# A change to a kernel

A Trainium2 kernel in raw Bass. Each change is traced through the code before it is run; then its result is given, and at the end why.

## The inputs

From the reference program:

~~~python
D_MODEL = 1024
BATCH = 1
SEQ = 512
DEPTH = 2
N_MIXERS = 2
EPS = 1e-6
LRU_WIDTH = 1280
LRU_BLOCKS = 10
LRU_BLOCK_W = LRU_WIDTH // LRU_BLOCKS
LRU_CONV = 4
LRU_C = 8.0
N_HEADS = 16
HEAD_DIM = 64
N_KV = 4
GROUP = N_HEADS // N_KV
N_BRANCH = 3
CMP_BLOCK = 32
CMP_STRIDE = 16
CMP_HIDDEN = 256
SEL_BLOCK = 64
N_SELECT = 8
WINDOW = 512
Q_BLOCK = 64
FORCED_BONUS = 1e4
NEG = -1e30
Q_COLS = N_HEADS * HEAD_DIM
KV_COLS = 2 * N_KV * HEAD_DIM
NSA_IN = Q_COLS + N_BRANCH * KV_COLS + N_BRANCH * N_HEADS
D_FF = 3072
FFN_CONV = 3
GRID_W = 64
Q_BLOCK_2 = 128
N_BRANCHES = 4
BRANCH_WIDTH = 256
A_Q_HEADS = 4
A_KV_HEADS = 2
A_HEAD_DIM = 64
ROPE_THETA = 10000.0
SSM_HEADS = 4
SSM_HEAD_DIM = 64
SSM_GROUPS = 2
SSM_STATE = 128
SSM_CONV = 5
SSM_CHUNK = 128
DIFF_HEADS = 4
DIFF_QK_DIM = 32
DIFF_V_DIM = 64
REL_BUCKETS = 32
REL_MAX_DIST = 128
SGU_GROUPS = 4
SGU_GROUP_DIM = 64
SGU_CHUNK = 128
N_EXPERTS = 16
EC_CAPACITY = 2
D_FF_EXPERT = 1024
PLE_DIM = 256
IN_WIDTH = sum(IN_SIZES)
def setup_inputs(seed=0):
    out = dict(first_inputs(seed))
    for name, value in second_inputs(seed + 1).items():
        if name != "x":
            out[name + "_2"] = value
    return out
def setup_inputs(seed=0):
    import zlib
    import numpy as np
    out = dict(_drawn_inputs(seed))
    spreads = {}
    factors = {'nsa_cmp_b1': 4.101,
     'g_qnorm_2': 8.0,
     'g_knorm_2': 8.0,
     'conv_b_2': 2.722,
     'd_skip_2': 4.017,
     'lambda_q2_2': 3.868,
     'lambda_k2_2': 5.006,
     'g_sgu_2': 2.762,
     'b_spatial_2': 2.82,
     'g_ple_2': 4.461}
    for name, (base, spread) in spreads.items():
        noise = np.random.default_rng([zlib.crc32(name.encode()), seed]).standard_normal(out[name].shape)
        drawn = base * np.exp(spread * noise) if base else spread * noise
        out[name] = __import__('jax').numpy.asarray(drawn.astype(out[name].dtype))
    for name, factor in factors.items():
        out[name] = (out[name] * factor).astype(out[name].dtype)
    return out
~~~

## The kernel

This version passes the check below. Parts that the changes do not touch are left out, as marked.

~~~python
from contextlib import ExitStack, contextmanager
import numpy as np
import concourse.bass as bass
from concourse import mybir
F32 = mybir.dt.float32
U32 = mybir.dt.uint32
F32R = mybir.dt.float32r
ALU = mybir.AluOpType
ACT = mybir.ActivationFunctionType
X = mybir.AxisListType.X
P = 128
TOK = 512
TT = TOK // P
D = 1024
KD = D // P
# ... lines 16 to 18 left out
LRU_N = LRU_W // P
# ... lines 20 to 24 left out
HEADS, KV, GROUP, HD = 16, 4, 4, 64
CMP, STRIDE, CMP_HID = 32, 16, 256
N_CMP = (TOK - CMP) // STRIDE + 1
SC_W = 32
# ... lines 29 to 33 left out
BUCKETS = 32
EXPERTS = 16
CAP = 2 * TOK // EXPERTS
SLOTS = EXPERTS * CAP
PLE = 256
# ... lines 39 to 45 stand in the diff
        ("lru_g", KD), ("lru_cw", LRU_N * LRU_K), ("lru_cb", LRU_N), ("gb0", LRU_N), ("gb1", LRU_N),
        ("a_param", LRU_N), ("ffn_g", 2 * KD), ("ffn_cw", 2 * FF_N * FF_K), ("ffn_cb", 2 * FF_N),
        ("nsa_g", KD), ("cmp_pos", 2 * CMP), ("cmp_b1", 4), ("mix_g", 2 * KD), ("q_g", 2), ("k_g", 2),
        ("ssm_cw", 2 * 6 * SSM_K), ("ssm_cb", 2 * 6), ("ssm_g", 4), ("diff_g", 2), ("moe_g", 2 * KD),
        ("ple_g", 2 * KD), ("final_g", KD), ("final1_g", KD), ("d_skip", 4), ("dt_bt", 16), ("a_logt", 16), ("lam", 8),
        ("sgu_g", 2 * BW), ("rel_bias", 4),
    ]
    at, out = 0, {}
# ... lines 54 to 61 left out
def const_tables():
    p = np.arange(P)[:, None]
    eye = np.eye(P)
    tables = {
# ... lines 66 to 72 left out
        "place": np.tile(np.arange(1, CAP + 1, dtype=float), (P, 1)),
# ... lines 74 to 100 left out
    at, cols, parts = 0, {}, []
# ... lines 102 to 107 left out
def bucket_table():
    rel = np.arange(-(TOK - 1), TOK)
    half, exact = BUCKETS // 2, BUCKETS // 4
# ... lines 111 to 118 left out
    def __init__(self, source, first, slots, width, ring=None):
# ... lines 120 to 122 left out
        self.before = []
class Steps:
# ... lines 125 to 129 left out
    def wait(self):
        self.eng.wait_ge(self.sem, self.n if self.trip is None else self.trip + self.n)
# ... lines 132 to 143 left out
def build(nc, io):
# ... lines 145 to 149 left out
    def sbuf(name, shape, dt=F32, parts=False):
        if parts:
            with nc.sbuf_tensor(name + "_r", shape, F32R) as same:
                rounded[name] = same
        return whole.enter_context(nc.sbuf_tensor(name, shape, dt))
    XT = sbuf("XT", [P, KD, TOK])
    HT = sbuf("HT", [P, KD, TOK], parts=True)
    RING = sbuf("RING", [P, 8, SLOT_W], parts=True)
    AR = sbuf("AR", [P, 24 * TOK], parts=True)
# ... lines 159 to 165 stand in the diff
    CST = sbuf("CST", [P, n_const], parts=True)
    PAR = sbuf("PAR", [P, n_par])
    G12 = SM[:, 300:300 + KD]
    R4 = SM[:, 308:308 + TT]
    PS = whole.enter_context(nc.psum_tensor("PS", [P, 8, TOK], F32))
    def par(name, i=0, n=1):
        at, _ = pcol[name]
        return PAR[:, bass.ds(at + i, n)]
    def cst(name, a=0, n=None):
        at, w = ccol[name]
        n = w - a if n is None else n
        return CST[:, at + a:at + a + n]
    def ar(chunk, n=1):
        return AR[:, chunk * TOK:(chunk + n) * TOK]
    def wk(chunk, n=1):
        return WK[:, chunk * TOK:(chunk + n) * TOK]
# ... lines 182 to 185 left out
    def bank(b, a=0, n=TOK):
        return PS[:, b, a:a + n]
    filled = [whole.enter_context(nc.semaphore(f"slot{k}_filled")) for k in range(8)]
    fills = [0] * 8
    moe_filled = [whole.enter_context(nc.semaphore(f"expert_slot{k}_filled")) for k in range(MOE_R)]
# ... lines 191 to 213 left out
        last.update(block=None, sems=sems, stack=stack)
# ... lines 215 to 230 left out
    def stage(names):
        names = names.split()
        last["n"] += 1
        if last["block"]:
            if last["stages"] == 1 and last["stack"]:
                next_in_block(last["block"])
            last["stages"] += 1
            sems = [last["own_stack"].enter_context(nc.semaphore(f"st{last['n']}_{n}")) for n in names]
            last["own"].extend(sems)
            yield last["block"], dict(zip(names, sems))
            return
        stack = ExitStack()
        sems = [stack.enter_context(nc.semaphore(f"st{last['n']}_{n}")) for n in names]
        with nc.Block() as block:
            clear_old(block)
            yield block, dict(zip(names, sems))
        free_old()
        last["sems"], last["stack"] = sems, stack
    def slot(w, j):
        return RING[:, w.ring[j], 0:w.width]
    def prefetch(sp, w, upto=None):
# ... lines 252 to 256 left out
    def stream(sp, w, used):
        with sp.Fori(1, w.units // w.slots) as i:
            for j in range(w.slots):
                sp.wait_ge(used, (i - 1) * w.slots + j + 1)
# ... lines 261 to 266 left out
    def split_act(act, s, highs):
        for k in range(KD):
            act.wait_ge(s["normed"], k + 1)
            high_part(highs[k], HT[:, k]).then_inc(s["x_high"], 1)
# ... lines 271 to 278 left out
    def defer_act(act, s, gain, highs, prev, first=0, end=KD):
        for k in range(first, end):
            prev.x_ready(act, k)
            nc.scalar.activation(r(highs[k]), XT[:, k], ACT.Copy, scale=gain(k)).then_inc(s["x_high"], 1)
# ... lines 283 to 323 left out
    def defer_inverse(dve, s, before, between, mean=None):
# ... lines 325 to 334 left out
    def r(ap):
        return bass.AP(tensor=rounded[ap.tensor.name], offset=ap.offset, ap=ap.ap)
    def high_part(out, x):
        return nc.scalar.activation(r(out), x, ACT.Copy)
    def low_part(out, x, high):
        return nc.vector.tensor_tensor(r(out), x, r(high).bitcast(F32), ALU.subtract)
# ... lines 341 to 344 left out
    def split_weights(pool, s, w, high, used, width=None):
        width = w.width if width is None else width
        def trip(i):
            for j in range(w.slots):
# ... lines 349 to 353 left out
                parts = lambda ap: ap.rearrange("p (k m) -> p k m", m=P)
# ... lines 355 to 361 left out
    def weight_high(act, s, w, u, j, trip, high, used, width=None):
# ... lines 363 to 379 left out
    def keep_busy(b, n):
        for _ in range(n):
            nc.tensor.matmul(bank(b, 0, P), cst("ident"), cst("ident"), start=True, stop=True)
# ... lines 383 to 401 left out
    class Output:
# ... lines 403 to 435 left out
        def pe(self, u, i=None, j=None, banks=range(KD), bank_free=None):
            s, w = self.s, self.w
            i, j = (u // w.slots, u % w.slots) if i is None else (i, j)
            final = isinstance(u, int) and u == w.units - 1
# ... lines 440 to 510 left out
    def recurrent():
        with stage("x0 x1 x2 x3 par1 par2 const1 const2 multiplied gates x_copied conv root2 gated dve_step squared paired summed mean "
# ... lines 513 to 637 left out
            def _(act):
# ... lines 639 to 695 left out
                for p in range(LRU_N // 2):
                    final = p + 1 == LRU_N // 2
# ... lines 698 to 726 left out
            def _(dve):
# ... lines 728 to 802 left out
                for p in range(LRU_N // 2):
                    final = p + 1 == LRU_N // 2
# ... lines 805 to 838 left out
    def ffn(l, following, prev):
# ... lines 840 to 845 left out
        with stage("used a_scaled conv gelu gated dve_step padded" + DEFER + OUT) as (block, s):
# ... lines 847 to 859 left out
            def _(pe):
                def pair(i, j, peeled=False):
                    n = i * 2 + j
                    pe.wait_ge(s["w_split"], 2 * n + 1)
                    if not peeled:
                        pe.wait_ge(s["a_scaled"], n - 1)
                    in_unit(w, 2 * j, j, WH, list(zip(XH, XL))).then_inc(s["used"], 1)
                    pe.wait_ge(s["w_split"], 2 * n + 2)
                    if not peeled:
                        pe.wait_ge(s["gated"], n - 1)
                    in_unit(w, 2 * j + 1, 2 + j, WH, list(zip(XH, XL))).then_inc(s["used"], 1)
# ... lines 871 to 967 left out
        return sum(1 if x.bias is None else 2 for x in items[0:n + 1])
# ... lines 969 to 1062 left out
    def block_part(v, n):
        h, q, a, odd = n // 8, n // 4 % 2, n // 2 % 2, n % 2
        rows = slice(64 * q, 64 * q + 64)
        src = ar(8 + 2 * v + h)[rows].rearrange("p (c l o) -> p o l c", l=STRIDE // 2, o=2)
        at, _ = pcol["cmp_pos"]
        first = at + v * CMP + a * STRIDE
# ... lines 1069 to 1199 left out
    with stage("used blocks hidden turned act_in padded k_in v_in k_out v_out hot rows rows_out rows_stored gain") as (block, s):
# ... lines 1201 to 1210 left out
        def _(dve):
# ... lines 1212 to 1223 left out
            for t in range(TT):
                dve.wait_ge(s["v_in"], t + 1)
                rows = slice(SC_W * t, SC_W * (t + 1))
# ... lines 1227 to 1296 left out
    def sparse_attention():
        with stage("scored maxed exped weighed turned copied summed_v o_copied dve_step spread" + OUT) as (block, s):
# ... lines 1299 to 1302 left out
            def place(n):
# ... lines 1304 to 1314 left out
            def _(pe):
                def score(n):
                    c, compressed, t, br = place(n)
                    pair = c // GROUP
# ... lines 1319 to 1343 left out
                def values(n):
                    c, compressed, t, br = place(n)
                    pair = c // GROUP
# ... lines 1347 to 1420 left out
            def _(dve):
# ... lines 1422 to 1440 left out
                def weigh(n):
                    c, compressed, t, br = place(n)
                    dve.wait_ge(s["exped"], counted(n))
                    if compressed:
                        first = 2 * GROUP * (c // GROUP) + c % GROUP
# ... lines 1446 to 1476 left out
        return sp.dma_start(SUM_ROWS[h], bass.AP(tensor=sums_dram.tensor, offset=h * TOK, ap=[[0, P], [12 * TOK, 2], [1, TOK]]))
# ... lines 1478 to 1497 left out
    def mix_project(l, prev):
# ... lines 1499 to 1522 left out
        with stage(sems + DEFER) as (block, s):
# ... lines 1524 to 1630 left out
                        mm = nc.tensor.matmul(bank(6, t * 4 + 2 * c, 2), SQ_KQ[1 + c][:, at], cst("half"), start=False, stop=True,
                                              skip_group_check=True)
# ... lines 1633 to 1667 left out
            def _(act):
# ... lines 1669 to 1673 left out
                def silu(i):
# ... lines 1675 to 1988 left out
    def mixers(l):
# ... lines 1990 to 2035 left out
        with stage("rows2 rows3 bias masked g_in scan_exped weighted y_in") as (block, s):
            @block.sync
            def _(sp):
                for h in (2, 3):
                    load_sums(sp, h).then_inc(s[f"rows{h}"], 16)
                sp.dma_start(BIAS, skewed).then_inc(s["bias"], 16)
                prefetch(sp, branch[l])
                for h in (2, 3):
                    sp.wait_ge(s[f"rows{h}"], 16)
# ... lines 2045 to 2056 left out
            def _(dve):
                for n in range(CUT):
                    scan_dve(dve, s, n)
                    if n in (3, 5):
                        dve.wait_ge(s[f"rows{2 + n // 4}"], 16)
# ... lines 2062 to 2073 left out
        with stage("gated squared summed mean spread inverse root normed o_out dve_step merge_step gates_in gates free o_scaled"
                   + ATT + HEAD_NORM + SPLIT + OUT) as (block, s):
            s = {**scanned, **s}
            out = Output(s, mix_out[l], arc, lambda eng, u: eng.wait_ge(s["merge_step"], 3 * u + 3),
                         [wk(8 + 2 * b, 2) for b in range(2)], [HT[:, 6 + b] for b in range(2)])
            @block.sync
            def _(sp):
# ... lines 2081 to 2088 stand in the diff
                    prefetch(sp, mix_out[l], 3 + j)
                prefetch(sp, mix_out[l])
                load_router(l)(sp)
                for used, slots in AHEAD_SLOTS:
                    if used:
                        sp.wait_ge(s["o_used"], used)
                    for u in slots:
                        moe_load(sp, l, u)
                    if not used:
                        sp.dma_start(PLE_P, io["ple_p"][l]).then_inc(ple_filled, 16)
                        sp.dma_start(PT_, io["pT"][l]).then_inc(ple_filled, 16)
                        moe_load_piece(sp, l, FIRST_PIECES, 0)
# ... lines 2101 to 2112 left out
                        mm = nc.tensor.matmul(bank(5, t * 4 + 2 * c, 2), wk(10 + c)[:, t * P:(t + 1) * P], cst("half"),
                                              start=True, stop=True)
# ... lines 2115 to 2177 left out
            def _(act):
                def x_high(k):
                    high_part(XH[k], XS[k]).then_inc(s["x_high"], 1)
                def square(c):
# ... lines 2182 to 2184 left out
                    nc.scalar.activation(wk(BR + 4 + c), bank(4 + c), ACT.Copy, scale=par("diff_g", l)).then_inc(s["hn_copied"], 1)
                def output(c):
                    act.wait_ge(s["summed_v"], GROUPED + TT * (c + 1))
                    nc.scalar.activation(wk(BR + c), bank(4 + c), ACT.Copy).then_inc(s["o_out"], 1)
# ... lines 2189 to 2234 left out
            def _(dve):
# ... lines 2236 to 2242 left out
                def x_low(n):
                    k = X_ORDER[n]
                    dve.wait_ge(s["x_high"], n + 1)
                    low_part(XS[k], XS[k], XH[k]).then_inc(s["x_low"], 1)
# ... lines 2247 to 2308 left out
                for u in range(2, KD):
                    out.dve(u)
                    if not l and u == 4:
                        for k in range(KD):
                            v.scalar_tensor_tensor(out=XT[:, k], in0=XT[:, k], scalar=par("final1_g", k), in1=R1,
                                                   op0=ALU.mult, op1=ALU.mult).then_inc(s["o_scaled"], 1)
                if not l:
                    dve.wait_ge(s["o_scaled"], KD)
# ... lines 2317 to 2338 stand in the diff
        to, at = [x for x in IN_PIECES[u % MOE_R] if x[1] <= n][-1]
        return to[:, (n - at) * TOK:(n - at + 1) * TOK]
    def moe_load(sp, l, u):
        if u % MOE_R < FIRST_PIECES:
            sp.dma_start(moe_slot(u), io["moe"][l, u]).then_inc(moe_filled[u % MOE_R], 16)
        else:
            for n in range(len(IN_PIECES[u % MOE_R])):
                moe_load_piece(sp, l, u, n)
    def moe_load_piece(sp, l, u, n):
        to, at = IN_PIECES[u % MOE_R][n]
        sp.dma_start(to, io["moe"][l, u][:, at * TOK:at * TOK + to.shape[1]]).then_inc(moe_filled[u % MOE_R], 16)
    def moe_arrived(pe, l, u):
        j = u % MOE_R
# ... lines 2352 to 2358 stand in the diff
    router_in = whole.enter_context(nc.semaphore("router_in"))
    ple_filled = whole.enter_context(nc.semaphore("ple_first_filled"))
# ... lines 2361 to 2367 stand in the diff
    PLE_LAST, PT_LAST = ar(22), ar(20, 2)
# ... lines 2369 to 2375 stand in the diff
        out = HOTS[parity].rearrange("p t (e c) -> p t e c", e=2)
# ... lines 2377 to 2382 stand in the diff
        SQ = [wk(k) for k in range(KD)]
        LT = wk(16)
        AT = wk(1)[0:EXPERTS]
        KEPT = [wk(2), wk(3), wk(16), wk(17)]
        TRI, MARKS = wk(18)[:, 0:P], wk(18)[:, 2 * P:2 * P + TT * EXPERTS]
        quad = lambda k: slice(QUAD * (k % 4), QUAD * (k % 4 + 1))
        VALS = wk(18)[0:EXPERTS, P:P + CAP]
        HALF = TOK // 2
        FOLDED = bank(1, 0, TT * (EXPERTS + 1)).rearrange("p (t e) -> p t e", t=TT)
        by_expert = lambda x: x.rearrange("p (t e) -> p t e", t=TT)
        per_token = lambda x: x.unsqueeze(2).to_broadcast([P, TT, EXPERTS])
        with stage("gpsimd_done ple_in ple_out squared sums_in lt_out folded mean root shifted act_exp aff_ready aff_t "
                   "tok_t tok_out picked marks_in marked dve_step") as (block, s):
# ... lines 2396 to 2402 stand in the diff
                sp.wait_ge(s["sums_in"], 1)
                moe_load(sp, l, FIRST_PIECES - 1)
                for n in range(PLE_EARLY):
                    sp.wait_ge(s["ple_out"], n + 1)
                    if n:
                        sp.wait_ge(ple_filled, PLE_SIGNALS * l + 32 + 16 * n)
                    sp.dma_start(ple_dram[:, n * TOK:(n + 1) * TOK], KEPT[n % 4]).then_inc(ple_filled, 16)
            @block.gpsimd
            def _(pool):
                pool.wait_ge(router_in, 16 * (l + 1))
                router = WR[:, :].rearrange("p (k e) -> p k e", k=KD)
                weight = par("moe_g", l * KD, KD).unsqueeze(2).to_broadcast([P, KD, QUAD])
                nc.gpsimd.tensor_tensor(router, router, weight, ALU.mult).then_inc(s["gpsimd_done"], 1)
                for k in range(KD):
                    prev.x_ready(pool, k)
                    nc.gpsimd.tensor_scalar(HT[:, k], XT[:, k], par("moe_g", l * KD + k), None, ALU.mult).then_inc(s["gpsimd_done"], 1)
                nc.gpsimd.tensor_scalar(TRI, cst("after"), 0.0, None, ALU.is_ge).then_inc(s["gpsimd_done"], 1)
            @block.tensor
            def _(pe):
# ... lines 2422 to 2427 left out
                def ple_product(n):
                    if not n:
                        pe.wait_ge(ple_filled, PLE_SIGNALS * l + 32)
# ... lines 2431 to 2454 left out
                for t in range(TT):
                    for half in range(2):
                        n = 2 * t + half
                        pe.wait_ge(s["gpsimd_done"], 4 * half + 5)
# ... lines 2459 to 2466 left out
                pe.wait_ge(s["ple_out"], PLE_EARLY - 1)
# ... lines 2468 to 2482 left out
            def _(act):
# ... lines 2484 to 2488 left out
                for at in (0, HALF):
                    nc.scalar.activation(LT[:, at:at + HALF], bank(0, at, HALF), ACT.Copy).then_inc(s["lt_out"], 1)
# ... lines 2491 to 2493 left out
                def keep(n):
                    act.wait_ge(s["ple_in"], n + 1)
                    if n >= 4:
                        act.wait_ge(ple_filled, PLE_SIGNALS * l + 32 + 16 * (n - 3))
                    nc.scalar.activation(KEPT[n % 4], bank(6 + n % 2), ACT.Copy).then_inc(s["ple_out"], 1)
# ... lines 2499 to 2509 left out
            def _(dve):
# ... lines 2511 to 2515 left out
                v.tensor_scalar(R4.unsqueeze(2), FOLDED[:, :, EXPERTS:EXPERTS + 1], 1.0 / D, EPS, ALU.mult, ALU.add).then_inc(s["mean"], 1)
# ... lines 2517 to 2527 left out
                for r in range(CAP // 8):
                    best, left = VALS[:, r * 8:(r + 1) * 8], AT if r else bank(0)[0:EXPERTS]
                    step(v.max(best, left))
                    ins = v.match_replace(AT, best, left, -1.0)
                    if r < CAP // 8 - 1:
                        step(ins)
                ins.then_inc(s["picked"], 1)
                dve.wait_ge(s["marks_in"], 1)
                v.tensor_scalar(MARKS, bank(6, 0, TT * EXPERTS), 0.0, None, ALU.is_lt).then_inc(s["marked"], 1)
                dve.wait_ge(s["marks_in"], 2)
                step(v.tensor_tensor(PLACES, by_expert(bank(1, 0, TT * EXPERTS)), by_expert(MARKS), ALU.mult))
# ... lines 2539 to 2546 stand in the diff
        CM = wk(18)
        ID, VALUE = SM[:, 0:1], SM[:, 1:2]
        class After:
            def __init__(self, s):
                self.s = s
            def x_ready(self, eng, k):
                eng.wait_ge(self.s["added"], (PAIRS - 1) * KD + k + 1)
            def bank_free(self, eng, b):
                eng.wait_ge(self.s["y_low"], (PAIRS - 1) * 2 + (b - 4) + 1)
        def back_bank(k, final):
# ... lines 2557 to 2569 stand in the diff
                    moe_load(sp, l, u)
                sp.wait_ge(s["used"], ALL - MOE_R + 6)
# ... lines 2572 to 2584 stand in the diff
                        mm = nc.tensor.matmul(bank(4 + k % 4, k // 4 * P, P), HN[:, t, k * P:(k + 1) * P],
                                              HOTS[0][:, t], start=(t == 0), stop=(t == TT - 1))
                    mm.then_inc(s["first_in"], 1)
                def matrix_step(i, first, b, rows, k):
                    u = i * UN + first + k
                    moe_arrived(pe, l, u)
                    for half in range(2):
                        for e in range(2):
                            mm = nc.tensor.matmul(bank(b + half)[e * CAP:(e + 1) * CAP], rows[:, k, e * CAP:(e + 1) * CAP],
                                                  moe_piece(u, 2 * e + half),
                                                  start=(k == 0), stop=(k == KD - 1))
                    mm.then_inc(s["used"], 1)
                def down_step(i, n):
                    u = i * UN + 2 * KD + n
                    moe_arrived(pe, l, u)
                    half = n // 4
                    for row in range(2):
                        k = 2 * (n % 4) + row
                        for e in range(2):
                            mm = nc.tensor.matmul(bank(4 + half)[e * CAP:(e + 1) * CAP], HI[:, k, e * CAP:(e + 1) * CAP],
                                                  moe_piece(u, 2 * row + e),
                                                  start=(k == 0), stop=(k == KD - 1))
                    mm.then_inc(s["used"], 1)
                def back_step(i, k, final=False):
                    if k == 0:
                        pe.wait_ge(s["combs"], i + 1)
                    if k % 4 == 0:
                        pe.wait_ge(s["y_low"], i * 2 + (k // 4 + 1))
                    b = back_bank(k, final)
                    if final and k in (2, 3):
                        pe.wait_ge(s["added"], i * KD + (k - 1))
                    if not final and k >= 6:
                        pe.wait_ge(s["added"], i * KD + (k - 5))
# ... lines 2618 to 2638 stand in the diff
                            for n in range(KD):
                                back_step(i - 1, n)
# ... lines 2641 to 2669 stand in the diff
                        if final and n in (5, 7):
# ... lines 2671 to 2693 stand in the diff
                    act.wait_ge(s["sel_out"], i * 3 + 3)
                    for half in range(2):
                        act.wait_ge(s["used"], i * UN + (2 * KD + 4 + 4 * half))
# ... lines 2697 to 2708 stand in the diff
                def y_low(i, halves=(0, 1)):
                    for half in halves:
                        dve.wait_ge(s["y_high"], i * 2 + (half + 1))
                        v.scalar_tensor_tensor(r(YL[:, half]), bank(4 + half), VALUE, r(YH[:, half]).bitcast(F32), ALU.mult,
                                               ALU.subtract).then_inc(s["y_low"], 1)
                def add_back(i, ks=range(KD), final=False):
# ... lines 2715 to 2727 stand in the diff
                    dve.wait_ge(s["used"], i * UN + 2 * KD)
                    for half in range(2):
                        v.tensor_tensor(HID[:, half], SG[:, half], bank(2 + half), ALU.mult).then_inc(s["hidden"], 1)
                    dve.wait_ge(s["sel_in"], i + 1)
                    chosen = bank(5, 0, EXPERTS + 1)
# ... lines 2733 to 2746 stand in the diff
                add_back(PAIRS - 1, range(2), True)
                y_low(PAIRS - 1, (1,))
                add_back(PAIRS - 1, range(2, 5), True)
                dve.wait_ge(s["n_high"], 2)
                low_part(slot(ple_w[l], 1), slot(ple_w[l], 1), PLE_HIGH[1]).then_inc(s["n_low"], 1)
                add_back(PAIRS - 1, range(5, KD), True)
        return After(s)
    PLE_HIGH = [EXTRA[:, 4 * TOK + b * SLOT_W:4 * TOK + b * SLOT_W + D] for b in range(2)]
    def embed(l, prev):
# ... lines 2756 to 2759 left out
        PARTS = [(t, half) for half in range(2) for t in range(TT)]
# ... lines 2761 to 2764 left out
        with stage("products_in gates_in scaled_in gates free added last_squared last_paired n_high n_low n_x_high "
                   "x_gained turned end_summed end_mean end_root end_inverse act_out dve_out stored" + DEFER) as (block, s):
            class After:
                def __init__(self, s):
                    self.s = s
                def x_ready(self, eng, k):
                    eng.wait_ge(s["added"], k + 1)
# ... lines 2772 to 2782 left out
            def last_pe(pe):
# ... lines 2784 to 2787 left out
                for t, b in enumerate(FIRST_HALF):
                    for k in range(4):
                        mm = turn_x(b, k, t)
                    mm.then_inc(s["turned"], 1)
# ... lines 2792 to 2801 left out
                for t in range(3):
                    turn_x(SECOND_HALF[t], KD - 1, t).then_inc(s["turned"], 1)
# ... lines 2804 to 2806 left out
                mm.then_inc(s["turned"], 1)
            @block.sync
            def _(sp):
                sp.wait_ge(prev.s["used"], ALL - 7)
                sp.wait_ge(ple_filled, PLE_SIGNALS * (l + 1))
# ... lines 2812 to 2814 left out
                sp.wait_ge(prev.s["used"], ALL - 2)
                sp.dma_start(ar(18, 2), ple_dram[:, 4 * TOK:PLE_EARLY * TOK]).then_inc(s["products_in"], 16)
                sp.dma_start(PT_LAST, io["pT"][l]).then_inc(s["products_in"], 16)
                sp.dma_start(PLE_LAST.rearrange("p (c m) -> p c m", c=2),
                             io["ple_p"][l].rearrange("p (c m) -> p c m", c=2)[:, :, PLE_EARLY * P:D]).then_inc(s["products_in"], 16)
                stream(sp, w, s["gates_in"])
                if end:
                    for n, (t, half) in enumerate(PARTS):
                        sp.wait_ge(s["dve_out" if n % 2 else "act_out"], n // 2 + 1)
                        sp.dma_start(io["out"][t * P:(t + 1) * P, half * TOK:(half + 1) * TOK], HT[:, n]).then_inc(s["stored"], 16)
                    sp.wait_ge(s["stored"], 16 * len(PARTS))
            @block.tensor
            def _(pe):
# ... lines 2828 to 2832 left out
                pe.wait_ge(prev.s["n_low"], 1)
                prev.bank_free(pe, 4)
                for k in range(KD):
                    pe.wait_ge(s["x_high"], k + 1)
                    heads(0, k)
                    if k == 3:
                        pe.wait_ge(prev.s["n_low"], 2)
# ... lines 2840 to 2871 left out
            def _(act):
# ... lines 2873 to 2877 left out
                high_part(WH[1], slot(w, 1)).then_inc(prev.s["n_high"], 1)
# ... lines 2879 to 2884 left out
                def finished(k):
                    act.wait_ge(s["added"], k + 1)
                    nc.scalar.activation(SQ[k], XT[:, k], ACT.Square).then_inc(s["last_squared"], 1)
                    nc.scalar.activation(XG[k], XT[:, k], ACT.Copy, scale=par("final_g", k)).then_inc(s["x_gained"], 1)
                for n in range(KD):
                    if 1 <= n < KD - 3:
                        high(n + 3)
                    if n == KD - 1 and not end:
                        act.wait_ge(s["gates_in"], KD)
                        for k in range(3):
                            act.wait_ge(s["added"], k + 1)
                            nc.scalar.activation(r(XH[k]), XT[:, k], ACT.Copy, scale=par("mix_g", (l + 1) * KD + k)).then_inc(s["n_x_high"], 1)
# ... lines 2897 to 2900 left out
                    if n in (4, 5) and not end:
                        arrived(act, mix_in[l + 1], n - 4)
                        high_part(MIX_HIGH[n - 4], slot(mix_in[l + 1], n - 4)).then_inc(s["n_high"], 1)
                if end:
# ... lines 2905 to 2909 left out
                    for n in range(0, 2 * TT, 2):
                        t, half = PARTS[n]
# ... lines 2912 to 2915 left out
            def _(dve):
# ... lines 2917 to 2936 left out
                    v.tensor_tensor(XT[:, n], XT[:, n], PR[n % 4], ALU.add).then_inc(s["added"], 1)
# ... lines 2938 to 2941 left out
                if end:
# ... lines 2943 to 2947 left out
                    for n in range(1, 2 * TT, 2):
                        t, half = PARTS[n]
# ... lines 2950 to 2986 left out
    def put(name, value, rows=P):
        at, w = cols[name]
# ... lines 2989 to 3046 left out
    for at, name in enumerate(("w_exp_gate_2", "w_exp_up_2")):
# ... lines 3048 to 3090 left out
~~~

## The check

Each version is built for the chip and then run in the instruction-level simulator with its race detector on. The run must end, and the outputs must be finite and agree with the reference within bounds. A version can fail by a data race, a semaphore race, a deadlock, NaN or inf, wrong values, a read of memory that it has not written, or a refusal by the build. The simulator fills memory that was never written with NaN and refuses most reads of bytes that still belong to an earlier tile.

## Change 1, to the kernel above

~~~diff
--- before.py
+++ after.py
@@ -39,7 +39,7 @@
 QUAD = 32
 SLOT_W = 10 * P
 MOE_W = 2 * D
-MOE_R = 19
+MOE_R = 16
 SPAN = TOK + 3 * P
 def param_columns():
     widths = [
@@ -159,7 +159,7 @@
     WK = sbuf("WK", [P, 20 * TOK], parts=True)
     EARLY = 3
     EXTRA = sbuf("EXTRA", [P, EARLY * MOE_W], parts=True)
-    OWN = sbuf("OWN", [P, 2 * MOE_W])
+    OWN = sbuf("OWN", [P, TT * D], parts=True)
     R1 = sbuf("R1", [P, TOK])[:, :]
     SM = sbuf("SM", [P, 464])
     WR = sbuf("WR", [P, KD * QUAD])
@@ -2081,8 +2081,6 @@
                 sp.wait_ge(s["masked"], 4)
                 sp.wait_ge(s["scan_exped"], exps(len(SCAN) - 1))
                 prefetch(sp, mix_out[l], 2)
-                for u in range(OWN_SLOTS):
-                    moe_load(sp, l, u)
                 stream(sp, w, s["gates_in"])
                 for j in range(4):
                     sp.wait_ge(s["gates_in"], KD * NB - 3 + j)
@@ -2317,22 +2315,18 @@
         return out
     RING_FLAT = RING.rearrange("p a n -> p (a n)")
     RING_AT = (2, 3, 4, 0, 1)
-    OWN_SLOTS, EARLY_SLOTS, FIRST_PIECES = 2, 2 + EARLY, 17
+    FIRST_PIECES = 15
     def moe_slot(u):
         j = u % MOE_R
-        if j < OWN_SLOTS:
-            return OWN[:, j * MOE_W:(j + 1) * MOE_W]
-        if j < EARLY_SLOTS:
-            j -= OWN_SLOTS
+        if j < EARLY:
             return EXTRA[:, j * MOE_W:(j + 1) * MOE_W]
-        if j < 10:
-            j = RING_AT[j - EARLY_SLOTS]
+        if j < 8:
+            j = RING_AT[j - EARLY]
             return RING_FLAT[:, j * MOE_W:(j + 1) * MOE_W]
-        if j < 16:
-            return ar(4 * (j - 10), 4)
+        if j < 14:
+            return ar(4 * (j - 8), 4)
         return wk(4, 4)
-    IN_PIECES = {17: [(cst("dist", 0, 2 * TOK), 0), (R1, 2), (wk(19), 3)],
-                 18: [(wk(2, 2), 0), (HT[:, 6:8].rearrange("p a t -> p (a t)"), 2)]}
+    IN_PIECES = {15: [(cst("dist", 0, 2 * TOK), 0), (R1, 2), (wk(19), 3)]}
     def moe_piece(u, n):
         if u % MOE_R < FIRST_PIECES:
             return moe_slot(u)[:, n * TOK:(n + 1) * TOK]
@@ -2352,7 +2346,9 @@
         each = 16 * (len(IN_PIECES[j]) if j >= FIRST_PIECES else 1)
         pe.wait_ge(moe_filled[j], each * (l * len(range(j, ALL, MOE_R)) + u // MOE_R + 1))
     HOTS = [wk(b).rearrange("p (t c) -> p t c", t=TT) for b in range(2)]
+    HOTS_OF_TWO = [wk(2 * b, 2).rearrange("p (t c) -> p t c", t=TT) for b in range(2)]
     HN = wk(8, 8).rearrange("p (t c) -> p t c", t=TT)
+    HN_HIGH = OWN[:, :].rearrange("p (t c) -> p t c", t=TT)
     SV = SM[:, 0:16].rearrange("p (a c) -> p a c", a=2)
     PLACES = SM[:, 344:344 + TT * EXPERTS].rearrange("p (t e) -> p t e", t=TT)
     AFID = SM[:, 256:256 + TT * (EXPERTS + 1)].rearrange("p (t e) -> p t e", t=TT)
@@ -2361,7 +2357,7 @@
     PLE_FIRST = cst("cos", 0, D)
     UN = 3 * KD
     ALL = EXPERTS // 2 * UN
-    AHEAD_SLOTS = [(0, (12, 13)), (4, (10, 8)), (6, (9, 5)), (7, (6,))]
+    AHEAD_SLOTS = [(0, (10, 11)), (4, (8, 6)), (6, (7, 3)), (7, (4,))]
     PLE_P, PT_ = ar(16, 4), ar(20, 2)
     PLE_EARLY = 6
     PLE_SIGNALS = 16 * (PLE_EARLY + 3)
@@ -2369,7 +2365,7 @@
     def load_router(l):
         def load(sp):
             sp.dma_start(WR[:, :], io["router"][l]).then_inc(router_in, 16)
-            for u in range(OWN_SLOTS, EARLY_SLOTS):
+            for u in range(EARLY):
                 moe_load(sp, l, u)
         return load
     def hot_places(i, parity):
@@ -2377,6 +2373,15 @@
         places = PLACES[:, :, bass.ds(i * 2, 2)].unsqueeze(3).to_broadcast([P, TT, 2, CAP])
         return nc.vector.tensor_tensor(out, cst("place").unsqueeze(1).unsqueeze(1).to_broadcast([P, TT, 2, CAP]), places,
                                        ALU.is_equal)
+    def hot_places_of_two(d):
+        out = HOTS_OF_TWO[d % 2].rearrange("p t (e c) -> p t e c", e=4)
+        places = PLACES[:, :, 4 * d:4 * d + 4].unsqueeze(3).to_broadcast([P, TT, 4, CAP])
+        return nc.vector.tensor_tensor(r(out), cst("place").unsqueeze(1).unsqueeze(1).to_broadcast([P, TT, 4, CAP]), places,
+                                       ALU.is_equal)
+    def hots_of(i):
+        if i < 2:
+            return HOTS[i]
+        return HOTS_OF_TWO[i // 2 % 2][:, :, i % 2 * P:(i % 2 + 1) * P]
     def route(l, prev):
         AF = AFID[:, :, 1:EXPERTS + 1]
         MX, SU, R4 = (SM[:, 324 + 4 * n:328 + 4 * n] for n in range(3))
@@ -2396,7 +2401,7 @@
             @block.sync
             def _(sp):
                 sp.wait_ge(prev.s["o_banked"], KD)
-                for u in (7, 11):
+                for u in (5, 9):
                     moe_load(sp, l, u)
                 moe_load_piece(sp, l, FIRST_PIECES, 1)
                 moe_load_piece(sp, l, FIRST_PIECES, 2)
@@ -2539,8 +2544,8 @@
                 hot_places(0, 0)
     def experts(l):
         PAIRS = EXPERTS // 2
-        XE_FLAT = HT[:, 0:2].rearrange("p a t -> p (a t)")
-        XE = XE_FLAT.rearrange("p (k c) -> p k c", k=KD)
+        XE_FLAT = [HT[:, at:at + 2].rearrange("p a t -> p (a t)") for at in (0, 6)]
+        XE = [x.rearrange("p (k c) -> p k c", k=KD) for x in XE_FLAT]
         HID = SG = YH = HT[:, 4:6]
         YL = HT[:, 2:4]
         HI = wk(16, 2).rearrange("p (k c) -> p k c", k=KD)
@@ -2557,13 +2562,12 @@
             if final:
                 return k - 4 if k >= 4 else 6 + k % 2
             return (6, 7, 2, 3, 4, 5, 6, 7)[k]
-        with stage("used first_in first_out x_in x_out silu hidden turned h_out y_high y_low combs back added hots sel_in sel_out n_high n_low") as (block, s):
+        with stage("used first_in first_out x_in x_out silu hidden turned h_out y_high y_low combs back added hots sel_in sel_out n_high n_low tok_high tok_low") as (block, s):
             @block.sync
             def _(sp):
-                for u in (14, 15):
+                for u in (12, 13):
                     moe_load(sp, l, u)
                 sp.wait_ge(ple_filled, PLE_SIGNALS * l + 32 + 16 * PLE_EARLY)
-                moe_load(sp, l, MOE_R - 1)
                 sp.dma_start(PLE_FIRST, io["ple"][l, 0]).then_inc(ple_filled, 16)
                 for u in range(MOE_R, ALL):
                     sp.wait_ge(s["used"], u - MOE_R + 1)
@@ -2572,13 +2576,27 @@
                 prefetch(sp, ple_w[l])
             @block.tensor
             def _(pe):
-                def token_step(i, parity, k):
+                def second_tokens(k):
                     if k == 0:
-                        pe.wait_ge(s["hots"], i)
+                        pe.wait_ge(s["hots"], 1)
                     for t in range(TT):
                         mm = nc.tensor.matmul(bank(k // 4, (k % 4) * P, P), HN[:, t, k * P:(k + 1) * P],
-                                              HOTS[parity][:, t], start=(t == 0), stop=(t == TT - 1))
+                                              HOTS[1][:, t], start=(t == 0), stop=(t == TT - 1))
                     if k == KD - 1:
+                        mm.then_inc(s["x_in"], 1)
+                def tokens_of_two(d, k):
+                    if k == 0:
+                        pe.wait_ge(s["hots"], d + 1)
+                    if k == 4:
+                        pe.wait_ge(s["x_out"], 4 * d - 1)
+                    out = bank(k // 2 % 2, k % 2 * 2 * P, 2 * P)
+                    for part in (HN_HIGH, HN):
+                        for t in range(TT):
+                            if d == 1 and k == 0:
+                                pe.wait_ge(s["tok_low"], 2 * t + 2)
+                            mm = nc.tensor.matmul(out, r(part[:, t, k * P:(k + 1) * P]), r(HOTS_OF_TWO[d % 2][:, t]),
+                                                  start=(part is HN_HIGH and t == 0), stop=(part is HN and t == TT - 1))
+                    if k % 4 == 3:
                         mm.then_inc(s["x_in"], 1)
                 def first_tokens(k):
                     for t in range(TT):
@@ -2618,21 +2636,29 @@
                     at = slice((k % 4) * P, (k % 4 + 1) * P)
                     nc.tensor.matmul(bank(b), r(YH[:, k // 4, at]), r(CM), start=True, stop=False)
                     nc.tensor.matmul(bank(b), r(YL[:, k // 4, at]), r(CM), start=False, stop=True).then_inc(s["back"], 1)
-                def select(parity):
+                def select(i):
                     for t in range(TT):
-                        mm = nc.tensor.matmul(bank(5, 0, EXPERTS + 1), HOTS[parity][:, t], AFID[:, t],
+                        mm = nc.tensor.matmul(bank(5, 0, EXPERTS + 1), hots_of(i)[:, t], AFID[:, t],
                                               start=(t == 0), stop=(t == TT - 1))
                     mm.then_inc(s["sel_in"], 1)
-                def pair(i, parity, first=False, final=False):
+                def pair(i):
+                    first, final = i == 0, i == PAIRS - 1
+                    d = (i + 1) // 2
+                    if first:
+                        tokens = second_tokens
+                    elif i % 2 and not final:
+                        tokens = lambda k: tokens_of_two(d, k)
+                    else:
+                        tokens = None
                     if first:
                         first_tokens(0)
                         first_tokens(1)
                     else:
-                        pe.wait_ge(s["x_out"], i)
+                        pe.wait_ge(s["x_out"], 1 + 4 * (i // 2))
                     for k in range(KD):
                         if first:
                             pe.wait_ge(s["first_out"], k + 1)
-                        matrix_step(i, 0, 0, XE, k)
+                        matrix_step(i, 0, 0, XE[i % 2], k)
                         if first and k + 2 < KD:
                             first_tokens(k + 2)
                         if not first and k == 6:
@@ -2641,29 +2667,29 @@
                     if not first:
                         pe.wait_ge(s["added"], i * KD - 4)
                     for k in range(KD):
-                        matrix_step(i, KD, 2, XE, k)
-                        if not final and k == 3:
+                        matrix_step(i, KD, 2, XE[i % 2], k)
+                        if tokens and k == 3:
                             pe.wait_ge(s["silu"], i + 1)
                             for n in range(4):
-                                token_step(i + 1, 1 - parity, n)
-                    if not final:
-                        token_step(i + 1, 1 - parity, 4)
-                        token_step(i + 1, 1 - parity, 5)
+                                tokens(n)
+                    if tokens:
+                        tokens(4)
+                        tokens(5)
                     if not first:
                         pe.wait_ge(s["added"], i * KD)
-                    select(parity)
+                    select(i)
                     for k in range(KD):
                         pe.wait_ge(s["hidden"], i * 2 + k // 4 + 1)
                         mm = nc.tensor.transpose(bank(6 + k // 4, (k % 4) * P, P), HID[:, k // 4, (k % 4) * P:(k % 4 + 1) * P],
                                                  cst("ident"))
-                    mm.then_inc(s["turned"], 1)
-                    if final:
-                        keep_busy(2, 5)
-                    else:
-                        token_step(i + 1, 1 - parity, 6)
-                        token_step(i + 1, 1 - parity, 7)
-                    pe.wait_ge(s["h_out"], i + 1)
+                        if k % 4 == 3:
+                            mm.then_inc(s["turned"], 1)
+                    if tokens:
+                        tokens(6)
+                        tokens(7)
                     for n in range(KD):
+                        if n in (0, 2):
+                            pe.wait_ge(s["h_out"], 2 * i + 1 + n // 2)
                         if n == 4:
                             pe.wait_ge(s["sel_out"], i * 3 + 3)
                         down_step(i, n)
@@ -2671,23 +2697,37 @@
                             back_step(i, n - 5, True)
                             back_step(i, n - 4, True)
                 for i in range(PAIRS):
-                    pair(i, i % 2, first=(i == 0), final=(i == PAIRS - 1))
+                    pair(i)
                 for k in range(4, KD):
                     back_step(PAIRS - 1, k, True)
             @block.scalar
             def _(act):
-                def taken(i):
-                    act.wait_ge(s["x_in"], i)
-                    nc.scalar.activation(XE_FLAT, PS[:, 0:2].rearrange("p b n -> p (b n)"),
-                                         ACT.Copy).then_inc(s["x_out"], 1)
-                def pair(i, parity, final=False):
+                def taken(group):
+                    act.wait_ge(s["x_in"], 2 + group)
+                    k = group % 2 * 4
+                    both = PS[:, 0:2].rearrange("p b (k e c) -> p (b k) e c", k=2, e=2)
+                    for e in range(2):
+                        nc.scalar.activation(XE[e][:, k:k + 4], both[:, :, e], ACT.Copy).then_inc(s["x_out"], 1)
+                def pair(i):
+                    final = i == PAIRS - 1
+                    gathers = i % 2 and not final
                     act.wait_ge(s["used"], i * UN + KD)
                     nc.scalar.activation(SG, PS[:, 0:2], ACT.Silu).then_inc(s["silu"], 1)
-                    act.wait_ge(s["turned"], i + 1)
-                    nc.scalar.activation(wk(16, 2), PS[:, 6:8].rearrange("p b n -> p (b n)"), ACT.Copy).then_inc(s["h_out"], 1)
-                    if not final:
-                        taken(i + 1)
-                    else:
+                    if gathers:
+                        taken(i - 1)
+                    for half in range(2):
+                        act.wait_ge(s["turned"], 2 * i + half + 1)
+                        nc.scalar.activation(HI[:, 4 * half:4 * half + 4].rearrange("p k c -> p (k c)"), bank(6 + half),
+                                             ACT.Copy).then_inc(s["h_out"], 1)
+                    if not i:
+                        act.wait_ge(s["x_in"], 1)
+                        nc.scalar.activation(XE_FLAT[1], PS[:, 0:2].rearrange("p b n -> p (b n)"), ACT.Copy).then_inc(s["x_out"], 1)
+                        for n in range(2 * TT):
+                            at = slice(n % 2 * TOK, (n % 2 + 1) * TOK)
+                            high_part(HN_HIGH[:, n // 2, at], HN[:, n // 2, at]).then_inc(s["tok_high"], 1)
+                    if gathers:
+                        taken(i)
+                    if final:
                         act.wait_ge(s["used"], ALL - MOE_R + EARLY)
                         act.wait_ge(ple_filled, PLE_SIGNALS * (l + 1))
                         high_part(PLE_HIGH[0][:, 0:D], PLE_FIRST).then_inc(s["n_high"], 1)
@@ -2697,12 +2737,9 @@
                         nc.scalar.activation(r(YH[:, half]), bank(4 + half), ACT.Copy, scale=VALUE).then_inc(s["y_high"], 1)
                 for k in range(KD):
                     act.wait_ge(s["first_in"], k + 1)
-                    nc.scalar.activation(XE[:, k], bank(4 + k % 4, k // 4 * P, P), ACT.Copy).then_inc(s["first_out"], 1)
-                pair(0, 0)
-                with act.Fori(0, PAIRS // 2 - 1) as i2:
-                    pair(i2 * 2 + 1, 1)
-                    pair(i2 * 2 + 2, 0)
-                pair(PAIRS - 1, 1, final=True)
+                    nc.scalar.activation(XE[0][:, k], bank(4 + k % 4, k // 4 * P, P), ACT.Copy).then_inc(s["first_out"], 1)
+                for i in range(PAIRS):
+                    pair(i)
             @block.vector
             def _(dve):
                 v = nc.vector
@@ -2715,13 +2752,18 @@
                     for k in ks:
                         dve.wait_ge(s["back"], i * KD + (k + 1))
                         v.tensor_tensor(XT[:, k], XT[:, k], bank(back_bank(k, final)), ALU.add).then_inc(s["added"], 1)
-                def pair(i, parity, first=False, final=False):
+                def pair(i):
+                    first, final = i == 0, i == PAIRS - 1
                     if not first:
                         y_low(i - 1)
-                    if not final:
-                        if not first:
-                            dve.wait_ge(s["sel_in"], i)
-                        hot_places(i + 1, 1 - parity).then_inc(s["hots"], 1)
+                    if first:
+                        hot_places(1, 1).then_inc(s["hots"], 1)
+                    elif i % 2 and not final:
+                        if i == 1:
+                            dve.wait_ge(ple_filled, PLE_SIGNALS * l + 32 + 16 * PLE_EARLY)
+                        else:
+                            dve.wait_ge(s["sel_in"], i - 1)
+                        hot_places_of_two((i + 1) // 2).then_inc(s["hots"], 1)
                     if not first:
                         add_back(i - 1)
                     dve.wait_ge(s["silu"], i + 1)
@@ -2733,14 +2775,16 @@
                     v.tensor_copy(ID, chosen[:, 0:1]).then_inc(s["sel_out"], 1)
                     for e in range(2):
                         rows = slice(e * CAP, (e + 1) * CAP)
-                        v.tensor_copy(VALUE[rows], chosen[rows, bass.ds(i * 2 + (1 + e), 1)]).then_inc(s["sel_out"], 1)
+                        v.tensor_copy(VALUE[rows], chosen[rows, i * 2 + 1 + e:i * 2 + 2 + e]).then_inc(s["sel_out"], 1)
                     dve.wait_ge(s["sel_out"], i * 3 + 3)
                     v.tensor_scalar(r(CM), cst("tok"), ID, None, ALU.is_equal).then_inc(s["combs"], 1)
-                pair(0, 0, first=True)
-                with dve.Fori(0, PAIRS // 2 - 1) as i2:
-                    pair(i2 * 2 + 1, 1)
-                    pair(i2 * 2 + 2, 0)
-                pair(PAIRS - 1, 1, final=True)
+                    if first:
+                        for n in range(2 * TT):
+                            dve.wait_ge(s["tok_high"], n + 1)
+                            at = slice(n % 2 * TOK, (n % 2 + 1) * TOK)
+                            low_part(HN[:, n // 2, at], HN[:, n // 2, at], HN_HIGH[:, n // 2, at]).then_inc(s["tok_low"], 1)
+                for i in range(PAIRS):
+                    pair(i)
                 dve.wait_ge(s["n_high"], 1)
                 low_part(PLE_FIRST, PLE_FIRST, PLE_HIGH[0][:, 0:D]).then_inc(s["n_low"], 1)
                 y_low(PAIRS - 1, (0,))
~~~

### Trace

1. Inventory, in diff order.
- `MOE_R` 19→16, and `moe_filled` shrinks with it.
- `OWN` keeps 4096 columns and gains an F32R twin.
- The two `OWN` loads leave the mixers.
- `moe_slot` and `IN_PIECES` are renumbered; the old slot 18 (`wk(2,2)`, `HT[6:8]`) goes.
- New names: `HOTS_OF_TWO` (wk 0-3) and `HN_HIGH` (`OWN`).
- `AHEAD_SLOTS`, `load_router` and route's `(7, 11)` are shifted by two.
- `XE` gets a second buffer, `HT[6:8]`.
- Tokens are gathered for two pairs at once in split F32R; new semaphores are `tok_high` and `tok_low`.
- `turned` and `h_out` count halves.
- The ACT and DVE loops are unrolled.

2. Is every first load present under the new numbers? `range(EARLY)` gives 0,1,2. `AHEAD_SLOTS` gives 10,11,8,6,7,3,4. Route gives 5,9, then `FIRST_PIECES - 1` = 14. Slot 15 gets piece 0 in the mixers and pieces 1 and 2 in route. Experts gives 12,13. That is 0 to 15, each once. Every buffer keeps its old moment of loading, because old index minus two names the same memory (old 12,13 were `ar(8..15)`, and new 10,11 are too). Each slot serves 192/16 = 12 units per layer, which is `len(range(j, ALL, MOE_R))`. Slot 15 counts 48 per unit.

3. Refills wait for `used >= u - MOE_R + 1`, so unit 16 waits for unit 0, and unit 191 waits for `used` 176, meaning unit 175 in the same slot. `ALL - MOE_R + EARLY` = 179 means unit 178, the last in slot 2, is read before `PLE_HIGH` overwrites EXTRA. `ALL - MOE_R + 6` = 182 frees slots 0 to 5, the same RING regions (2, 3, 4) as before. These close.

4. Do embed's fixed numbers still fit? After `ALL - 2` = 190 it writes `ar(18, 2)`, `ar(20, 2)` and `ar(22)`, which are slots 12 and 13. Their last units are 188 and 189, so `used` 190 covers both exactly. After `ALL - 7` = 185 only slots 0 to 8 are free: EXTRA, RING and `ar(0..3)`. The destination of that load is in lines left out. Units 190 and 191 now sit in `wk(4,4)`, `dist`, `R1` and `wk(19)` rather than in `OWN`. Embed's early `XH` writes, released by the final `added` counts, are also unseen. These points stay undecided.

5. HOTS overlap. For i=1, DVE writes `HOTS_OF_TWO[1]` = wk 2,3, which were `KEPT` store sources. It waits for `PLE_SIGNALS*l + 32 + 96`, that is two loads and six stores; SP issues the next increment, `PLE_FIRST`, only after the same count, so no later DMA can fill it in. For i=3, d=2 overwrites wk 0,1, and `sel_in >= 2` means both selects reading `HOTS[0]` and `HOTS[1]` have finished. For i=5, d=3 overwrites wk 2,3 after `sel_in >= 4`. `second_tokens` precedes those selects on PE, and the Trainium skill (TensorE page) states that matmuls start and complete in program order.

6. Did the removed slot-18 load protect `HI`, which covers `KEPT` chunks wk 16,17? Stores 2 and 3 read them. SP waits for stores 0 to 4 before issuing store 5, and issues units 12,13 later; PE needs those units before the transposes that precede `h_out`. So `HI` is written after the stores.

7. Counts. `x_in`: 1 from pair 0, then 2,3 (pair 1), 4,5 (pair 3) and 6,7 (pair 5). `taken(group)` waits for `2 + group`, with groups 0,1 / 2,3 / 4,5. `x_out`: 1, then +2 per group, giving 5, 9, 13. PE waits `1 + 4*(i//2)`: 1 for pair 1, 5 for pairs 2 and 3, 13 for pairs 6 and 7. At `k == 4`, `4*d - 1` is 3, 7, 11, exactly after the first group's two copies. `hots` reaches 2, 3, 4 against `d + 1`. Every count matches.

8. PSUM. For `tokens_of_two`, k=0,1 fill bank 0, k=2,3 bank 1, and k=4..7 repeat this after ACT has read them. PE waits for `silu` first, so banks 0 and 1 have been read. During the first copies PE is in banks 2 and 3. The second 256 columns' `start` clears bits, not data, over the bank (Trainium skill, PSUM page), and the first 256 columns have finished accumulating. The view `p b (k e c) -> p (b k) e c` has strides 512 and 256, which merge, so e=0 is pair 2d and e=1 is pair 2d+1.

9. Can `taken` overwrite an `XE[1]` still in use by pair 1? Group 0 writes k 0..3. Its `x_in` comes from a matmul issued after up steps 0..3, so those reads have completed. Group 1 follows all eight up steps. `XE[0]` belongs to pair 0, already past. The first `XE[1]` write waits for `x_in >= 1`, after PE's route reads of HT.

10. HN split. ACT starts `high_part` after `x_in >= 1`, so both full-precision gathers are done. DVE subtracts in place after `tok_high` n+1. PE's d=1 waits for `tok_low` 2t+2, covering both halves of row block t, and through it the high part. Both F32R operands and the hots are written through `r(...)`; `OWN` and `WK` have twins. High plus low keeps the value, and the 0/1 hots are exact.

11. Deadlock? ACT in pair 0 does `h_out`, the `XE[1]` copy and eight highs, then y_high; DVE gives `sel_out` and `combs` before waiting on `tok_high`. In odd pairs ACT's `taken(i - 1)` needs tokens 0..3, which need `silu` only. ACT's second `taken` follows `h_out`, so down steps are not held. Down n=0,1 read `HI` k 0..3 after `2*i+1`, and n=2 waits for `2*i+2`. No cycle appears.

12. Space is unchanged: `OWN` is 4*1024 = 2*2048 columns. Semaphores fall by three and rise by two. DVE's 4-D broadcast has the rank of the old `hot_places`.

13. Weighing: the printed accesses all close. The riskiest new one is the in-place low part of HN, closed by `x_in >= 1` through `tok_high` and by `tok_low` at `2 * t + 2`. What remains is embed's left-out writes against later-finishing slots, where a data race is conceivable; the printed `ALL - 2` fits the new slots exactly. The forecast is a pass.

Verdict before the run: it passes the check (chance of passing: 75 in 100).

### Result

The version read memory that it had not written, or went out of bounds.

~~~text
RuntimeError: Attempt to read data for sbuf tensor WK (id: 14) accessed memory that's potentially conflicting with
  - WK_r (line 152, 
~~~

## Trying a fix

The message reports a read through `WK` of bytes that belong to `WK_r`, its F32R twin; the text is cut before addresses and the instruction. `hot_places_of_two` writes `r(out)`, so the new one-hot chunks belong to `WK_r`. `tokens_of_two` reads them through `r(...)`, but `select` passes plain `hots_of(i)[:, t]`. For i of 2 and above that is `HOTS_OF_TWO` seen as `WK`; the first such read is pair 2, chunks 2 and 3, written for d = 1. The change added both lines. `select` needs fp32 operands beside `AFID`, so the repair reads the twin with `.bitcast(F32)`, as `low_part` does. `HOTS[0]` and `HOTS[1]` are written plainly and stay. The split `HN` and `HN_HIGH` are already read through `r(...)`; the other printed reads match their writers.

~~~diff
--- before.py
+++ after.py
@@ -2379,8 +2379,8 @@
         return nc.vector.tensor_tensor(r(out), cst("place").unsqueeze(1).unsqueeze(1).to_broadcast([P, TT, 4, CAP]), places,
                                        ALU.is_equal)
-    def hots_of(i):
+    def hots_of(i, t):
         if i < 2:
-            return HOTS[i]
-        return HOTS_OF_TWO[i // 2 % 2][:, :, i % 2 * P:(i % 2 + 1) * P]
+            return HOTS[i][:, t]
+        return r(HOTS_OF_TWO[i // 2 % 2][:, t, i % 2 * P:(i % 2 + 1) * P]).bitcast(F32)
     def route(l, prev):
         AF = AFID[:, :, 1:EXPERTS + 1]
@@ -2639,5 +2639,5 @@
                 def select(i):
                     for t in range(TT):
-                        mm = nc.tensor.matmul(bank(5, 0, EXPERTS + 1), hots_of(i)[:, t], AFID[:, t],
+                        mm = nc.tensor.matmul(bank(5, 0, EXPERTS + 1), hots_of(i, t), AFID[:, t],
                                               start=(t == 0), stop=(t == TT - 1))
                     mm.then_inc(s["sel_in"], 1)
~~~

Every `select` from pair 2 on now reads the tensor that wrote the one-hot values, at the same addresses and as fp32; 0 and 1 survive rounding exactly. No count, wait or space changes. The risk is a fault hidden so far: embed's left-out loads and writes meet units 185 to 191 in other memory than before, and a left-out read of `WK` may meet bytes of the twin. The printed waits fit, so a pass is more likely. Chance of passing: 76 in 100.

The patched version passed the check.

The run confirms that `select` reading the one-hots under their writer's name clears the refusal, and the version as patched was not run on a chip. The bytes, addresses, fp32 type and order are those of the failing version, so the patch only quiets the check. It gives up no overlap and no part of the change. A bitcast returned by `hots_of` alone is the same idea in fewer lines. The forecast's words on embed guess at left-out lines.

## Why change 1 failed

The rule follows from the message and the passing run: bytes last written under one tensor name may not, in most reads, be read under the other. `sbuf` makes both names for one address by closing the twin's `with` before it allocates the F32 tensor. Before the change, `hot_places` wrote `HOTS` plainly, and `token_step` and `select` read it plainly.

Only the checker objects: PE has passed `hots` >= 2 before `select(2)`, and 0 and 1 are exact in F32R. No chip run is given.

The trace in hindsight. Step 10 went wrong by stopping short. It noted that "Both F32R operands and the hots are written through `r(...)`", but never listed the other reader of the hots. Step 5 counted the selects through `sel_in`, those that read wk 2,3 included, but only for slot reuse. The trace assumed that equal addresses and a met semaphore made the read legal.

The printed code shows the habit to compare with: `low_part` reads `r(high).bitcast(F32)` and `y_low` reads `r(YH[:, half]).bitcast(F32)`, while `hots_of` returned a bare `HOTS_OF_TWO` slice.

The slot and `used` counts of steps 2 and 3 and the `x_out` and `hots` counts of step 7 hold on recount. Step 13's "the printed accesses all close" is false, and its remaining doubt about embed concerned a different fault. Step 11's claim that tokens 0..3 "need `silu` only" is false too: `tokens_of_two` also waits for `hots` at `k == 0`, and for `tok_low` when `d == 1`. Neither wait depends on the copy that follows, so step 11's conclusion of no deadlock stands, and the patched version ran to its end. Step 5's "`second_tokens` precedes those selects on PE" is false for `select(0)`: `tokens(6)` and `tokens(7)` of pair 0 follow it and read `HOTS[1]`. They precede `select(1)`, which gives the second count of `sel_in`, so the reuse of wk 0,1 is still ordered.

To carry over. When a change starts writing a buffer through its F32R twin, list every reader of those bytes, minor ones such as a selection matmul included, and check that each reads under the twin's name, with a bitcast where F32 is wanted.
